# A change to a kernel

A Trainium2 kernel in raw Bass. Each change is traced through the code before it is run; then its result is given, and at the end why.

## The inputs

From the reference program:

~~~python
D_MODEL = 1024
BATCH = 1
SEQ = 2048
DEPTH = 1
DN_HEADS = 4
DN_HEAD_DIM = 128
DN_WIDTH = DN_HEADS * DN_HEAD_DIM
DN_CONV = 5
DN_CHUNK = 64
N_DIR = 2
SWA_Q_HEADS = 8
SWA_KV_HEADS = 2
SWA_HEAD_DIM = 64
SWA_WIDTH = SWA_Q_HEADS * SWA_HEAD_DIM
SWA_KV_WIDTH = SWA_KV_HEADS * SWA_HEAD_DIM
WINDOW = 128
BLOCK = 128
ROPE_THETA = 10000.0
EPS = 1e-6
MIX_WIDTH = DN_WIDTH + SWA_WIDTH
SPLITS = (DN_WIDTH, DN_WIDTH, DN_WIDTH, DN_WIDTH, N_DIR * DN_HEADS, N_DIR * DN_HEADS,
          SWA_WIDTH, SWA_KV_WIDTH, SWA_KV_WIDTH, SWA_WIDTH)
IN_WIDTH = 4 * DN_WIDTH + 2 * N_DIR * DN_HEADS + 2 * SWA_WIDTH + 2 * SWA_KV_WIDTH
CHUNK = 64
N_LEFT_CHUNKS = 8
BAND = (N_LEFT_CHUNKS + 1) * CHUNK
ATT_HEADS = 8
ATT_HEAD_DIM = 64
D_ATT = ATT_HEADS * ATT_HEAD_DIM
D_CONV = D_MODEL // 2
CONV_WIDTH = 3
MAX_REL = 128
N_REL = 2 * MAX_REL + 1
NEG_BIG = -1e30
IN_SIZES = (D_ATT, D_ATT, D_ATT, D_ATT, D_CONV, D_CONV, D_CONV, D_CONV, D_MODEL, D_MODEL)
IN_COLS = sum(IN_SIZES)
def setup_inputs(seed=0):
    out = dict(first_inputs(seed))
    for name, value in second_inputs(seed + 1).items():
        if name != "x":
            out[name + "_2"] = value
    return out
def setup_inputs(seed=0):
    import zlib
    import numpy as np
    out = dict(_drawn_inputs(seed))
    spreads = {}
    factors = {'norm_w': 3.812,
     'dn_out_norm_w': 19.309,
     'swa_q_norm_w': 8.0,
     'swa_k_norm_w': 8.0,
     'swa_sinks': 8.0,
     'rel_bias_2': 64.0,
     'conv_b_2': 64.0,
     'norm_g_2': 8.0,
     'w_att_out_2': 5.694}
    for name, (base, spread) in spreads.items():
        noise = np.random.default_rng([zlib.crc32(name.encode()), seed]).standard_normal(out[name].shape)
        drawn = base * np.exp(spread * noise) if base else spread * noise
        out[name] = __import__('jax').numpy.asarray(drawn.astype(out[name].dtype))
    for name, factor in factors.items():
        out[name] = (out[name] * factor).astype(out[name].dtype)
    return out
~~~

## The kernel

This version passes the check below. Parts that the changes do not touch are left out, as marked.

~~~python
from contextlib import ExitStack
import numpy as np
import concourse.bass as bass
from concourse import mybir
F32 = mybir.dt.float32
F32R = mybir.dt.float32r
BF16 = mybir.dt.bfloat16
I32 = mybir.dt.int32
ALU = mybir.AluOpType
ACT = mybir.ActivationFunctionType
AX_X = mybir.AxisListType.X
P = 128
SEQ = 2048
TILES = SEQ // P
# ... lines 15 to 17 left out
NCOL = 512
# ... lines 19 to 30 left out
HD = 64
# ... lines 32 to 35 left out
HUGE = 3e38
START = 1
# ... lines 38 to 40 left out
        self.nc, self.name, self.stack, self.used, self.last = nc, name, ExitStack(), [], last
# ... lines 42 to 54 left out
    def sb(self, name, shape, dt=F32):
        return self.stack.enter_context(self.nc.sbuf_tensor(f"{self.name}_{name}", shape, dt))
    def ps(self, name, shape):
        return self.stack.enter_context(self.nc.psum_tensor(f"{self.name}_{name}", shape, F32))
    def sem(self, name):
        self.used.append(self.nc.alloc_semaphore(f"{self.name}_{name}"))
        engines = (self.nc.gpsimd, self.nc.scalar, self.nc.vector, self.nc.tensor, self.nc.gpsimd)
        engines[len(self.used) % len(engines)].sem_inc(self.used[-1], START)
        return self.used[-1]
    def sems(self, name, n):
        return [self.sem(f"{name}{i}") for i in range(n)]
# ... lines 66 to 70 left out
        mm = nc.tensor.matmul(out, al, bh, start=False, stop=(last and i == n - 1))
    return mm
def keep_warm(nc, out, warm, n):
    for _ in range(n):
        nc.tensor.matmul(out, warm[:, 0:P], warm[:], start=True, stop=True)
# ... lines 76 to 86 left out
    raw = [c.sb(f"wraw{s}", [P, KT, P]) for s in range(2)]
    whi = [c.sb(f"whi{s}", [P, KT, P], F32R) for s in range(2)]
    wlo = [c.sb(f"wlo{s}", [P, KT, P], F32R) for s in range(2)]
# ... lines 90 to 93 left out
        mm = split_products(nc, out[:, at], [(whi[:, k, :], wlo[:, k, :], hi[:, k, at], lo[:, k, at])
                                             for k in range(KT)])
# ... lines 96 to 99 left out
    PAIRS = TILES // 2
    with Ctx(nc, "np", USED) as c:
        S = range(2)
        raw, whi, wlo = weight_tiles(c)
        wrow = c.sb("wrow", [P, DM])
        ident = c.sb("ident", [P, P])
# ... lines 106 to 121 left out
        turned = c.sems("turned", 2)
# ... lines 123 to 300 left out
            def turn(p):
                for e, t, s, at in rows_of(p):
                    pe.wait_ge(xs_ready[s], t // 4 + 1 + START)
                    pe.wait_ge(h_lo[e], p + START)
                    for k in range(KT):
                        part = slice(k * P, (k + 1) * P)
                        mm = nc.tensor.transpose(pt[e][:, part], xb[s][:, part], ident[:])
                    mm.then_inc(turned[e], 1)
# ... lines 309 to 348 left out
        S = range(2)
        raw = [c.sb(f"wraw{s}", [P, 2, WR]) for s in S]
        whi = c.sb("whi", [P, KT, WR], F32R)
        wlo = c.sb("wlo", [P, KT, WR], F32R)
        ob = [c.sb(f"ob{s}", [P, WR]) for s in S]
        ident = c.sb("ident", [P, P])
# ... lines 355 to 382 left out
        normed = c.sems("normed", 2)
# ... lines 384 to 611 left out
        whi = c.sb("whi", [P, KT, WIDTH], F32R)
        wlo = c.sb("wlo", [P, KT, WIDTH], F32R)
        ob = [c.sb(f"ob{s}", [P, WIDTH]) for s in range(2)]
        logits = c.sb("logits", [P, TILES, 2 * GATES])
        tri = c.sb("tri", [P, 3, P])
        bias = c.sb("bias", [P, GATES])
# ... lines 618 to 665 left out
            def store(t):
                sp.wait_ge(copied[t % 2], t // 2 + 1 + START)
                sp.dma_start(out[t], ob[t % 2][:]).then_inc(stored[t % 2], 16)
# ... lines 669 to 786 left out
def delta_scan(nc, consts, z_masks, t1_masks, pack, gates, o, warm):
# ... lines 788 to 795 left out
    with Ctx(nc, "ds", USED) as c:
        ident = c.sb("ident", [P, P])
# ... lines 798 to 803 left out
        gb = [[c.sb(f"gb{d}{b}", [P, GB, 4]) for b in B] for d in D]
# ... lines 805 to 811 left out
        t1 = [c.sb(f"t1{d}", [P, 4, HP]) for d in D]
# ... lines 813 to 819 left out
        ob = [c.sb(f"ob{d}", [P, W]) for d in D]
        state = [c.sb(f"state{d}", [P, 4, P]) for d in D]
        ps = [c.ps(f"ps{d}", [P, 4, W]) for d in D]
# ... lines 823 to 827 left out
        gate_in = [c.sems(f"gate_in{d}", 2) for d in D]
# ... lines 829 to 890 left out
            def load_gates(i, b, d):
                sp.dma_start(gb[d][b][:], gates[d, tile_of(d, i), :, 4 * GA:].rearrange(
                    "p (k h) -> p k h", h=4)).then_inc(gate_in[d][b], 16)
# ... lines 894 to 1000 left out
            def turn(k, b, n, d):
                dve.wait_ge(u_copied[d], k * NL + n + START)
                if d == 0:
                    ins = nc.vector.transpose(tt[d][:], u[d][b][:])
                else:
                    for g in B:
                        ins = nc.vector.transpose(tt[d][side(g, d)], u[d][b][at_half[g]])
                ins.then_inc(tt_done[d], 1)
# ... lines 1009 to 1035 left out
                def turns(n):
                    if more:
                        for d in D:
                            turn(i + 1, 1 - b, n, d)
# ... lines 1040 to 1209 left out
        def _(pe):
# ... lines 1211 to 1231 left out
            def level_u(k, n):
# ... lines 1233 to 1236 left out
                for h in range(4):
                    for d in D:
                        for g in B:
                            rows = side(g, d)
# ... lines 1241 to 1263 left out
            def last_x(k):
# ... lines 1265 to 1267 left out
                for h in range(4):
                    for d in D:
                        near, turned = at_half[d], side(d, d)
# ... lines 1271 to 1370 left out
def gates_rope(nc, raw, first_split, hi, lo, gate_out, consts, rows, norm_row, cos, sin, out, warm):
    NH = 10
    W = NH * HD
# ... lines 1374 to 1376 left out
    PAIRS = TILES // 2
    with Ctx(nc, "gr", USED) as c:
        S = range(2)
        whi = [first_split[0], c.sb("whi1", [P, KT, P], F32R)[:]]
        wlo = [first_split[1], c.sb("wlo1", [P, KT, P], F32R)[:]]
        ob = [c.sb(f"ob{s}", [P, NCOL]) for s in S]
        ident = c.sb("ident", [P, P])
# ... lines 1384 to 1389 left out
        st = [c.sb(f"st{s}", [P, 4, 2, NH]) for s in S]
# ... lines 1391 to 1414 left out
        scaled = c.sems("scaled", 2)
        turned = c.sems("turned", 2)
# ... lines 1417 to 1423 left out
        def _(sp):
# ... lines 1425 to 1438 left out
            def store(u):
                s = u % 2
                sp.wait_ge(copied[s], u // 2 + 1 + START)
                sp.dma_start(gate_out[u // 4, :, (u % 4) * NCOL:(u % 4 + 1) * NCOL], ob[s][:]).then_inc(stored[s], 16)
# ... lines 1443 to 1566 left out
        def _(act):
# ... lines 1568 to 1587 left out
            def copy_turned(t):
                s = t % 2
                act.wait_ge(turned[s], t // 2 + 1 + START)
                act.wait_ge(rope_stored, 16 * t + START)
                nc.scalar.copy(yt[:].rearrange("p a t -> p (a t)"), pt[s][:, 0:5 * P]).then_inc(turn_copied[s], 1)
                act.wait_ge(turn_copied[s], t // 2 + 1 + START)
                act.dma_start(out[t], yt[:]).then_inc(rope_stored, 16)
# ... lines 1595 to 1617 left out
        def _(pe):
            def unit(u):
# ... lines 1620 to 1625 left out
                split_products(nc, pp[s][:], [(whi[n % 2][:, k, :], wlo[n % 2][:, k, :], hi[:, k, at], lo[:, k, at])
                                              for k in range(KT)]).then_inc(product[s], 1)
            def turn(t):
                s = t % 2
                pe.wait_ge(scaled[s], t // 2 + 1 + START)
                pe.wait_ge(turn_copied[s], t // 2 + START)
                for a in range(5):
                    mm = nc.tensor.transpose(pt[s][:, a * P:(a + 1) * P], y[s][:, a, :], ident[:])
                mm.then_inc(turned[s], 1)
            keep_warm(nc, pp[0][:], warm, 4)
            for p in range(PAIRS):
                unit(2 * p)
                if p == 0:
                    pe.wait_ge(const_in, N_CONST + START)
                if p > 0:
                    turn(2 * p - 1)
# ... lines 1642 to 1648 stand in the diff
    first, end, ahead = span
    scale = float(HD) ** -0.5
# ... lines 1651 to 1656 stand in the diff
        sink = c.sb("sink", [P, 2, 8])
# ... lines 1658 to 1666 stand in the diff
        rd = [c.sb(f"rd{half}", [P, 2, P]) for half in S]
# ... lines 1668 to 1685 stand in the diff
        inverted = c.sems("inverted", 2)
        den_inv = c.sems("den_inv", 2)
        spread_done = c.sems("spread_done", 2)
        rd_copied = c.sems("rd_copied", 2)
        normed = c.sems("normed", 2)
        half_done = c.sems("half_done", 2)
        half_gated = c.sem("half_gated")
        if merge:
            merge_in = c.sem("merge_in")
            merge_w_in = c.sem("merge_w_in")
            merge_hi = c.sem("merge_hi")
            merge_lo = c.sem("merge_lo")
        gate_in = c.sems("gate_in", 2)
        stored = c.sems("stored", 2)
        bias_in = c.sems("bias_in", PAIRS)
        if later:
# ... lines 1702 to 1707 left out
            head_eps = c.sems("head_eps", 2)
            head_root = c.sem("head_root")
# ... lines 1710 to 1712 left out
        sinks = sink_rows is not None
        n_const = 1 + 2 * sinks
        bias_parts = 1 if sinks else PAIRS
        LD = load_tile.n_dma
        def wait(eng, sem, count):
            if count > 0:
                eng.wait_ge(sem, count + START)
        def span_of(t):
# ... lines 1721 to 1732 stand in the diff
            sp.dma_start(ident[:], consts[:, C_ID * P:(C_ID + 1) * P]).then_inc(const_in, 16)
            for part in range(bias_parts):
                load_bias(sp, bias, part).then_inc(bias_in[part], 16)
            if sinks:
                for a in range(2):
                    sp.dma_start(sink[:, a, :], sink_rows.to_broadcast([P, 8])).then_inc(const_in, 16)
            if later:
                w_out, delta_o, gate_rows, norm_row, ident_src = later.sources
                for s in S:
                    for d in range(2):
                        sp.dma_start(later.of[s][:, d, :], delta_o[d, s]).then_inc(delta_in[s], 16)
            with sp.Fori(1, TILES) as t:
                sp.wait_ge(tile_in, t * (LD * 16) + START)
                load_tile(sp, t, qr, kr, vr, tile_in)
            if merge:
                sp.dma_start(merge.raw[:, 0:4, :], merge.w_att[0]).then_inc(merge_w_in, 16)
                sp.dma_start(merge.raw[:, 4:8, :], merge.w_conv[0]).then_inc(merge_w_in, 16)
                sp.dma_start(merge.clo[:].bitcast(F32), merge.yconv.rearrange("m p t -> p m t")).then_inc(merge_in, 16)
                sp.wait_ge(merge_w_in, 32 + START)
                sp.wait_ge(merge_in, 16 + START)
            if later:
                sp.dma_start(later.raw[:], w_out).then_inc(raw_in, 16)
                sp.dma_start(later.wrow[:], norm_row.to_broadcast([P, P])).then_inc(row_const_in, 16)
                sp.dma_start(later.ident[:], ident_src[:, C_ID * P:(C_ID + 1) * P]).then_inc(row_const_in, 16)
                for s in S:
                    sp.dma_start(later.gate[s][:], gate_rows[s]).then_inc(row_const_in, 16)
# ... lines 1759 to 1762 left out
        if later:
            @block.gpsimd
            def _(pool):
                for s in S:
                    pool.wait_ge(delta_in[s], 32 + START)
                    of = later.of[s]
                    nc.gpsimd.tensor_tensor(of[:, 0, :], of[:, 0, :], of[:, 1, :], ALU.add).then_inc(both_summed[s], 1)
                    pool.wait_ge(both_summed[s], 1 + START)
# ... lines 1771 to 1849 stand in the diff
                        den_sum[half], 1)
                    dve.wait_ge(den_sum[half], t + 1 + START)
                nc.vector.reciprocal(den[s][:, 3, at], den[s][:, 0, at]).then_inc(inverted[half], 1)
                dve.wait_ge(inverted[half], t + 1 + START)
                wait(dve, spread_done[half], t)
                nc.vector.tensor_copy(rden[half][:].rearrange("p r (g d) -> p (r g) d", g=2),
                                      den[s][:, 3, at].unsqueeze(2).to_broadcast([P, 4, HD])).then_inc(den_inv[half], 1)
# ... lines 1857 to 1865 stand in the diff
                    dve.wait_ge(gate_in[s], 16 * u + 16 + START)
                    dve.wait_ge(half_done[half], t + 1 + START)
                    ins = nc.vector.tensor_tensor(ob[s][:, pair, :], ob[s][:, pair, :], gb[s][:, pair, :], ALU.mult)
                    ins.then_inc(normed[s] if half else half_gated, 1)
                elif half:
                    dve.wait_ge(half_done[half], t + 1 + START)
                    dve.sem_inc(normed[s], 1)
# ... lines 1873 to 1919 stand in the diff
                                     AX_X).then_inc(head_summed[s], 1)
                dve.wait_ge(head_summed[s], 1 + START)
                nc.vector.tensor_scalar(later.st[s][:, 1, :], later.st[s][:, 0, :], 1.0 / P, EPS, ALU.mult,
                                        ALU.add).then_inc(head_eps[s], 1)
            def round_off(i):
# ... lines 1925 to 1959 stand in the diff
                act.wait_ge(sink_diff[half], t + 1 + START)
                nc.scalar.activation(den[s][:, 2, at], den[s][:, 1, at], ACT.Exp).then_inc(sink_exp[half], 1)
# ... lines 1962 to 2015 stand in the diff
            return stack.enter_context(nc.sbuf_tensor(f"ahead_{name}", shape, dt))
        self.sources = w_out, delta_o, gate_rows, norm_row, consts
        self.raw = sb("raw", [P, KT, DM])
        self.whi = sb("whi", [P, KT, DM], F32R)
        self.wlo = sb("wlo", [P, KT, DM], F32R)
        self.of = [sb(f"of{s}", [P, 2, DN_W]) for s in range(2)]
        self.gate = [sb(f"gate{s}", [P, DN_W]) for s in range(2)]
        self.st = [sb(f"st{s}", [P, 4, 4]) for s in range(2)]
        self.wrow = sb("wrow", [P, P])
        self.ident = sb("ident", [P, P])
    PIECES = 16
    def piece(self, tile, i):
        half = slice((i % 2) * NCOL, (i % 2 + 1) * NCOL)
        return tile[:, i // 2, half]
def mix_output(nc, delta_o, sw_fm, gate_rows, gate_fm, ahead, x, out, warm):
    W = DN_W
    with Ctx(nc, "mo", USED) as c:
        S = range(2)
        ident, wrow, whi, wlo = ahead.ident, ahead.wrow, ahead.whi, ahead.wlo
        of, gate, st = ahead.of, ahead.gate, ahead.st
# ... lines 2036 to 2094 left out
        def _(dve):
            def rows(j, t):
# ... lines 2097 to 2175 left out
        def _(pe):
            def turn(j, t):
                i, s, u = of_pair(j, t)
                pe.wait_ge(m["gated"][s], u + 1 + START)
                pe.wait_ge(m["lo_ready"][s], u + START)
                for k in range(4):
                    mm = nc.tensor.transpose(pt[s][:, k * P:(k + 1) * P], mix[s][:, k * P:(k + 1) * P], ident[:])
                mm.then_inc(m["turned"][s], 1)
# ... lines 2184 to 2217 left out
def norm_combine(nc, name, x, norm_row, consts, chi, clo, later, w_first, w_raw, w_split, warm):
    PAIRS = TILES // 2
    with Ctx(nc, name, USED) as c:
        S = range(2)
# ... lines 2222 to 2224 left out
        ident = c.sb("ident", [P, P])
# ... lines 2226 to 2236 left out
        turned = c.sems("turned", 4)
# ... lines 2238 to 2256 left out
        def tile(n, e):
            return (TILES // 2) * (1 - n % 2) + 4 * e + n // 2
# ... lines 2259 to 2288 left out
        def _(act):
            def roots(n):
                q = n % 2
                for e in S:
# ... lines 2293 to 2295 left out
                    nc.scalar.activation(xs[s][:], xb[s][:], ACT.Square,
                                         accum_out=stat[q][:, 0, e:e + 1]).then_inc(sumsq[q], 1)
# ... lines 2298 to 2393 left out
STEPS = 7
# ... lines 2395 to 2401 left out
def project_second(nc, w_tiles, conv_w, consts, chi, clo, later, raw, w_split, qk, v_rows, z, yconv, sig, warm):
    KINDS = second_units()
    NU = len(KINDS)
# ... lines 2405 to 2419 left out
        S = range(2)
        t1 = c.sb("t1", [P, K4W, P])
        t2 = c.sb("t2", [P, K4W, P])
        whi = [w_split[0]] + [c.sb(f"whi{i}", [P, K4W, P], F32R)[:] for i in range(1, STEPS)]
        wlo = [w_split[1]] + [c.sb(f"wlo{i}", [P, K4W, P], F32R)[:] for i in range(1, STEPS)]
# ... lines 2425 to 2428 left out
        ob = [c.sb(f"ob{s}", [P, 2, NCOL]) for s in S]
# ... lines 2430 to 2433 left out
        ident = c.sb("ident", [P, P])
# ... lines 2435 to 2503 left out
            def store(b, u):
                R, j, what = UNITS[u]
                if what in PLAIN:
                    out, first = PLAIN[what]
                    m = 2 * (j - first) + COLS_OF[b]
                    at = slice(R * HALF + ROWS_OF[b] * NCOL, R * HALF + (ROWS_OF[b] + 1) * NCOL)
                    if what == "qk":
                        sp.wait_ge(added[b], u + 1 + START)
                    else:
                        sp.wait_ge(shaped[b], shapes(b, u) + 1 + START)
                    sp.dma_start(out[m, :, at], out_block(b)).then_inc(stored[b], 16)
# ... lines 2515 to 2819 left out
        def sb(name, shape, dt):
            return stack.enter_context(nc.sbuf_tensor(f"merge_{name}", shape, dt))
        self.yconv, self.w_att, self.w_conv = yconv, w_att, w_conv
        self.clo = sb("clo", [P, 4, SEQ], F32R)
        self.raw = sb("raw", [P, 8, P], F32)
        self.whi = sb("whi", [P, 8, P], F32R)
        self.wlo = sb("wlo", [P, 8, P], F32R)
class FinalAhead:
    def __init__(self, nc, stack, w_out):
        self.w_out = w_out
        self.raw = stack.enter_context(nc.sbuf_tensor("final_raw", [P, 3 * KT // 4, DM], F32))
def merge_branches(nc, att_fm, ahead, final, sig, out, warm):
    K4 = 4
    with Ctx(nc, "mb", USED) as c:
        S = range(2)
        G = range(GROUPS)
# ... lines 2836 to 2838 left out
        clo, raw, w_att, w_conv = ahead.clo, ahead.raw, ahead.w_att, ahead.w_conv
        whi = [ahead.whi, c.sb("whi1", [P, 2 * K4, P], F32R)]
        wlo = [ahead.wlo, c.sb("wlo1", [P, 2 * K4, P], F32R)]
# ... lines 2842 to 2995 left out
def final_output(nc, m_fm, ahead, x, norm_row, out, warm):
    with Ctx(nc, "fo", USED) as c:
        S = range(2)
        wrow = c.sb("wrow", [P, DM])
        raw3 = c.sb("raw3", [P, KT // 4, DM])
        whi = c.sb("whi", [P, KT, DM], F32R)
        wlo = c.sb("wlo", [P, KT, DM], F32R)
# ... lines 3003 to 3008 left out
        st = [c.sb(f"st{s}", [P, 4]) for s in S]
# ... lines 3010 to 3019 left out
        raw = [ahead.raw[:, at, :] for at in pieces[:3]] + [raw3[:]]
# ... lines 3021 to 3129 left out
def build(nc, d, out, scratch, stack, stage=lambda name: True):
    proj_fm = scratch("qkv_fm", [DN_TILES, P, SEQ])
    gate_rows = scratch("gate_rows", [TILES, P, 512])
    gate_fm = scratch("gate_fm", [4, P, SEQ])
# ... lines 3134 to 3139 left out
    warm = stack.enter_context(nc.sbuf_tensor("warm", [P, NCOL], BF16))
    if stage("dense1"):
        with nc.sbuf_tensor("h_hi", [P, KT, SEQ], F32R) as hi, nc.sbuf_tensor("h_lo", [P, KT, SEQ], F32R) as lo:
            norm_project(nc, d["x"], d["norm_w"], d["consts"], d["w_fm1"], d["conv1"], hi, lo, proj_fm, warm)
            with nc.sbuf_tensor("gate_raw", [P, KT, 512], F32) as gate_raw:
                rows_prepare(nc, d["w_rows1"], hi, lo, proj_rows, d["consts"], proj_fm, pack, warm, gate_raw[:],
                             d["w_gate1"][0])
                with nc.sbuf_tensor("gate_hi", [P, KT, P], F32R) as gate_hi, \
                        nc.sbuf_tensor("gate_lo", [P, KT, P], F32R) as gate_lo:
# ... lines 3149 to 3155 left out
    with ExitStack() as held:
        ahead = MixAhead(nc, held, d["w_out1"], delta_o, gate_rows, d["dn_norm"], d["consts"])
# ... lines 3158 to 3169 left out
    if stage("dense2"):
        with nc.sbuf_tensor("h2_hi", [P, N_COMB, 4, K4W, P], F32R) as chi, \
                nc.sbuf_tensor("h2_lo", [P, N_COMB, 4, K4W, P], F32R) as clo, \
                nc.sbuf_tensor("w2_raw", [P, 2, 2, K4W, P], F32) as w_raw, \
                nc.sbuf_tensor("w2_hi", [P, K4W, P], F32R) as w_hi, nc.sbuf_tensor("w2_lo", [P, K4W, P], F32R) as w_lo:
# ... lines 3175 to 3179 left out
    with ExitStack() as held:
        merge = MergeAhead(nc, held, yconv_fm, d["w_att2"], d["w_conv2"])
        if stage("ca"):
            chunk_attention(nc, d, qk_fm, v_rows, z_fm, att_fm, merge, warm)
        final = FinalAhead(nc, held, d["w_out2"])
        if stage("merge"):
            merge_branches(nc, att_fm, merge, final, sig_fm, m_fm, warm)
# ... lines 3187 to 3191 left out
def chunk_attention(nc, d, qk_fm, v_rows, z_fm, out, merge, warm):
    def load_tile(sp, t, qr, kr, vr, sem):
        at = bass.ds(t * P, P)
        sp.dma_start(qr[:, :, at], qk_fm[0:4, :, at].rearrange("m p t -> p m t")).then_inc(sem, 16)
        sp.dma_start(kr[:, :, at], qk_fm[4:8, :, at].rearrange("m p t -> p m t")).then_inc(sem, 16)
        sp.dma_start(vr[:, bass.ds(t, 1), :], v_rows[t].unsqueeze(1)).then_inc(sem, 16)
# ... lines 3198 to 3204 stand in the diff
        at = bass.ds(t * P, P)
        sp.dma_start(qr[:, :, at], rope_fm[t, :, 0:4, :]).then_inc(sem, 16)
        sp.dma_start(kr[:, :, at], rope_fm[t, :, 4:5, :]).then_inc(sem, 16)
        sp.dma_start(vr[:, bass.ds(t, 1), :], rows[t, :, SWV_AT:SWV_AT + P].unsqueeze(1)).then_inc(sem, 16)
# ... lines 3209 to 3215 stand in the diff
    w, w2 = a["w_in"][0], a["w_in_2"][0]
    nq = 3 * DN_W
    r = np.arange(P)
    low = r[:, None] <= r[None, :]
    big = np.float32(3e38)
    band = np.concatenate([np.where(r[None, :] >= r[:, None], 0, -big / 16), np.zeros((P, P)),
                           np.where(r[None, :] <= r[:, None], 0, -big / 16)], axis=1)
    consts = np.concatenate([np.eye(P), low, low.T, np.ones((P, P)), np.where(low, 0, -big),
# ... lines 3224 to 3232 left out
    inv_freq = np.float32(10000.0) ** (-np.arange(0, HD, 2, dtype=np.float32) / HD)
# ... lines 3234 to 3292 left out
~~~

## The check

Each version is built for the chip and then run in the instruction-level simulator with its race detector on. The run must end, and the outputs must be finite and agree with the reference within bounds. A version can fail by a data race, a semaphore race, a deadlock, NaN or inf, wrong values, a read of memory that it has not written, or a refusal by the build. The simulator fills memory that was never written with NaN and refuses most reads of bytes that still belong to an earlier tile. The race detector takes semaphore waits and drains, with what follows from them, as order. Queue order serves between TensorE's matmuls and transposes, except in the row-tile case below; on another engine it does not order a compute instruction's write after an earlier compute instruction's read, whatever the distance. It also counts as data races, when nothing orders them, two engines on one PSUM bank and 32-partition quadrant, reads included; two matmuls from different row tiles of one tiling mode into one bank and quadrant; and two Pool instructions in which different Q7 cores both read or both write the same 16 partitions, the cores being counted from each operand's start partition. A wait on an engine's compute instruction covers its earlier compute instructions. Most reads of SBUF or PSUM bytes last written under another tensor's name are refused, padding included.

## Change 1, to the kernel above

~~~diff
--- before.py
+++ after.py
@@ -1642,7 +1642,7 @@
                 unit(2 * p + 1)
                 turn(2 * p)
             turn(TILES - 1)
-def attention(nc, name, warm, n_warm, consts, load_tile, n_kt, bias_of, bias_shape, load_bias, sink_rows, lanes, shapes, span, out,
+def attention(nc, name, warm, n_warm, consts, load_tile, n_kt, bias_of, bias_shape, load_bias, sink_rows, lanes, shapes, span, deep, out,
               later=None, gate_fm=None, merge=None):
     key_tile, value_at = lanes
     nq, nk_tiles, vw = shapes
@@ -1651,6 +1651,11 @@
     S = range(2)
     G = range(2)
     PAIRS = 4
+    SLOTS = range(2 * deep)
+    GROUPS_OF = PAIRS // deep
+    NQ = TILES * GROUPS_OF
+    HALF_OF = 2 // deep
+    kp = n_kt * P
     with Ctx(nc, name, USED) as c:
         ident = c.sb("ident", [P, P])
         bias = c.sb("bias", bias_shape)
@@ -1658,9 +1663,9 @@
         qr = c.sb("qr", [P, nq, SEQ])
         kr = c.sb("kr", [P, nk_tiles, SEQ])
         vr = c.sb("vr", [P, TILES, vw])
-        neg = [c.sb(f"neg{g}", [P, n_kt * P]) for g in G]
-        pr = [[c.sb(f"pr{r}{g}", [P, n_kt * P]) for g in G] for r in S]
-        prt = [[c.sb(f"prt{r}{g}", [P, n_kt * P]) for g in G] for r in S]
+        neg = [c.sb(f"neg{k}", [P, kp]) for k in SLOTS]
+        pr = [[c.sb(f"pr{r}{k}", [P, kp]) for k in SLOTS] for r in S]
+        prt = [c.sb(f"prt{r}", [P, 2 * deep, kp]) for r in S]
         nmx = [c.sb(f"nmx{s}", [P, 8]) for s in S]
         den = [c.sb(f"den{s}", [P, 4, 8]) for s in S]
         rden = [c.sb(f"rden{half}", [P, 2, P]) for half in S]
@@ -1668,18 +1673,20 @@
         ob = [c.sb(f"ob{s}", [P, PAIRS, P]) for s in S]
         gb = [c.sb(f"gb{s}", [P, PAIRS, P]) for s in S] if gate_fm is not None else None
         bank = 512 if n_kt * P <= 512 else 1024
-        s_ps = [c.ps(f"s{g}", [P, bank]) for g in G]
-        t_ps = c.ps("t", [P, 1024])
-        o_ps = [c.ps(f"o{half}", [P, 4, P]) for half in S]
+        s_ps = [c.ps(f"s{k}", [P, bank]) for k in SLOTS]
+        t_ps = [c.ps(f"t{b}", [P, 4, P]) for b in range(3)]
+        o_ps = c.ps("o", [P, 4, P])
         const_in = c.sem("const_in")
         tile_in = c.sem("tile_in")
         scaled = c.sem("scaled")
-        scored = c.sems("scored", 2)
-        max_done = c.sems("max_done", 2)
-        exp_done = c.sems("exp_done", 2)
-        turned = c.sems("turned", 2)
-        pt_copied = c.sems("pt_copied", 2)
-        weighed = c.sems("weighed", 2)
+        scored = c.sems("scored", 2 * deep)
+        max_done = c.sems("max_done", 2 * deep)
+        exp_done = c.sems("exp_done", 2 * deep)
+        last_turned = c.sem("last_turned")
+        last_copied = c.sem("last_copied")
+        turned = c.sems("turned", 2 * deep)
+        pt_copied = c.sems("pt_copied", 2 * deep)
+        weighed = c.sems("weighed", 2 * deep)
         sink_diff = c.sems("sink_diff", 2)
         sink_exp = c.sems("sink_exp", 2)
         den_sum = c.sems("den_sum", 2)
@@ -1721,12 +1728,16 @@
             lo = max(0, t + ahead + 1 - n_kt)
             n = min(TILES, t + ahead + 1) - lo
             return t, t // 2, t % 2, lo, n, (n_kt - (t + ahead + 1 - lo)) * P
-        def program(tile, flush):
-            for t in range(TILES):
-                tile(span_of(t - 1) if t else None, span_of(t))
-            flush(span_of(TILES - 1))
-        def lagged(before, now, m, lag):
-            return (now, m - lag) if m >= lag else (before, m - lag + PAIRS)
+        def group(q):
+            return span_of(q // GROUPS_OF), deep * (q % GROUPS_OF)
+        def half_ending(q):
+            return (span_of(q // GROUPS_OF), (q % GROUPS_OF) // HALF_OF) if 0 <= q < NQ and (q + 1) % HALF_OF == 0 else None
+        def bank_of(q, k):
+            return k if n_kt > 4 else (2 * deep * q + k) % 3
+        def bank_before(q, k):
+            return (q - 1, k) if n_kt > 4 else divmod(2 * deep * q + k - 3, 2 * deep)
+        def last_tiles(q):
+            return max(0, q + 1 - GROUPS_OF * (4 - ahead)) if n_kt > 4 else 0
         @block.sync
         def _(sp):
             load_tile(sp, 0, qr, kr, vr, tile_in)
@@ -1771,79 +1782,81 @@
                     nc.gpsimd.tensor_tensor(of[:, 1, :], of[:, 0, :], of[:, 0, :], ALU.mult).then_inc(both_squared[s], 1)
         @block.tensor
         def _(pe):
-            keep_warm(nc, t_ps[:, 0:NCOL], warm, n_warm)
+            keep_warm(nc, t_ps[0][:].rearrange("p a q -> p (a q)"), warm, n_warm)
             pe.wait_ge(const_in, 16 * n_const + START)
-            def scores(now, m):
-                t, u, s, lo, n, b0 = now
-                M = PAIRS * t + m
-                if m == 0:
+            def scores(q):
+                (t, u, s, lo, n, b0), m0 = group(q)
+                if m0 == 0:
                     pe.wait_ge(tile_in, LD * 16 * min(TILES, t + ahead + 1) + START)
-                for g in G:
-                    wait(pe, max_done[g], M)
-                for a in range(0, n * P, 512):
-                    w = min(512, n * P - a)
+                for p in range(deep):
                     for g in G:
-                        rows = slice(HD * g, HD * g + HD)
-                        mm = nc.tensor.matmul(s_ps[g][:, a:a + w], qr[rows, m, t * P:(t + 1) * P],
-                                              kr[rows, key_tile(m), lo * P + a:lo * P + a + w], start=True, stop=True)
-                        if a + w == n * P:
-                            mm.then_inc(scored[g], 1)
-            def turn(now, m, g):
-                t, u, s, lo, n, b0 = now
-                M = PAIRS * t + m
-                pe.wait_ge(exp_done[g], M + 1 + START)
-                wait(pe, pt_copied[1 - g], M + g)
-                for a in range(n):
-                    mm = nc.tensor.transpose(t_ps[:, a * P:(a + 1) * P], pr[m % 2][g][:, a * P:(a + 1) * P], ident[:])
-                mm.then_inc(turned[g], 1)
-            def values(now, m):
-                t, u, s, lo, n, b0 = now
-                M = PAIRS * t + m
-                half = m // 2
-                for g in G:
-                    pe.wait_ge(pt_copied[g], M + 1 + START)
-                if m % 2 == 0:
-                    wait(pe, half_done[half], t)
-                for a in range(n):
+                        wait(pe, max_done[2 * p + g], q)
+                    m = m0 + p
+                    for a in range(0, n * P, 512):
+                        w = min(512, n * P - a)
+                        for g in G:
+                            rows = slice(HD * g, HD * g + HD)
+                            mm = nc.tensor.matmul(s_ps[2 * p + g][:, a:a + w], qr[rows, m, t * P:(t + 1) * P],
+                                                  kr[rows, key_tile(m), lo * P + a:lo * P + a + w], start=True, stop=True)
+                            if a + w == n * P:
+                                mm.then_inc(scored[2 * p + g], 1)
+            def turns(q):
+                (t, u, s, lo, n, b0), m0 = group(q)
+                for k in SLOTS:
+                    pe.wait_ge(exp_done[k], q + 1 + START)
+                    q1, k1 = bank_before(q, k)
+                    wait(pe, pt_copied[k1], q1 + 1)
+                    for a in range(min(n, 4)):
+                        mm = nc.tensor.transpose(t_ps[bank_of(q, k)][:, a, :], pr[q % 2][k][:, a * P:(a + 1) * P], ident[:])
+                    mm.then_inc(turned[k], 1)
+                if n > 4:
+                    wait(pe, last_copied, last_tiles(q) - 1)
+                    for k in SLOTS:
+                        mm = nc.tensor.transpose(t_ps[2][:, k, :], pr[q % 2][k][:, 4 * P:5 * P], ident[:])
+                    mm.then_inc(last_turned, 1)
+            def values(q):
+                (t, u, s, lo, n, b0), m0 = group(q)
+                half = m0 // 2
+                if half_ending(q):
+                    pe.wait_ge(rd_copied[half], t + 1 + START)
+                if m0 % 2 == 0:
+                    wait(pe, half_done[1 - half], t + half)
+                if n > 4:
+                    pe.wait_ge(last_copied, last_tiles(q) + START)
+                for p in range(deep):
                     for g in G:
-                        v0 = value_at(m, g)
-                        mm = nc.tensor.matmul(o_ps[half][HD * g:HD * g + HD, m % 2, :], vr[:, lo + a, v0:v0 + HD],
-                                              prt[m % 2][g][:, a * P:(a + 1) * P], start=(a == 0), stop=(a == n - 1))
-                        if a == n - 1:
-                            mm.then_inc(weighed[g], 1)
+                        pe.wait_ge(pt_copied[2 * p + g], q + 1 + START)
+                    for a in range(n):
+                        for g in G:
+                            k = 2 * p + g
+                            v0 = value_at(m0 + p, g)
+                            mm = nc.tensor.matmul(o_ps[HD * g:HD * g + HD, (m0 + p) % 2, :], vr[:, lo + a, v0:v0 + HD],
+                                                  prt[q % 2][:, k, a * P:(a + 1) * P], start=(a == 0), stop=(a == n - 1))
+                            if a == n - 1:
+                                mm.then_inc(weighed[k], 1)
             def spread(now, half):
                 t, u, s, lo, n, b0 = now
                 pe.wait_ge(den_inv[half], t + 1 + START)
+                wait(pe, half_done[1 - half], t + half)
                 for r in range(2):
-                    mm = nc.tensor.transpose(o_ps[half][:, 2 + r, :], rden[half][:, r, :], ident[:])
+                    mm = nc.tensor.transpose(o_ps[:, 2 + r, :], rden[half][:, r, :], ident[:])
                 mm.then_inc(spread_done[half], 1)
-            def behind(before, now, m):
-                t1, m1 = lagged(before, now, m, 1)
-                t2, m2 = lagged(before, now, m, 2)
-                if t1:
-                    turn(t1, m1, 0)
-                if t2:
-                    values(t2, m2)
-                if t1:
-                    turn(t1, m1, 1)
-                if t2 and m2 % 2:
-                    spread(t2, m2 // 2)
-            def tile(before, now):
-                for m in range(PAIRS):
-                    scores(now, m)
-                    behind(before, now, m)
-            def flush(last):
-                behind(last, None, 0)
-                values(last, PAIRS - 1)
-                spread(last, 1)
-            program(tile, flush)
+            for q in range(NQ + 2):
+                if q < NQ:
+                    scores(q)
+                if half_ending(q - 2):
+                    spread(*half_ending(q - 2))
+                if 1 <= q <= NQ:
+                    turns(q - 1)
+                if q >= 2:
+                    values(q - 2)
         @block.vector
         def _(dve):
             def denominators(now, half):
                 t, u, s, lo, n, b0 = now
                 at = slice(4 * half, 4 * half + 4)
-                for g in G:
-                    dve.wait_ge(exp_done[g], PAIRS * t + 2 * half + 2 + START)
+                for k in SLOTS:
+                    dve.wait_ge(exp_done[k], (GROUPS_OF * t + HALF_OF * (half + 1)) + START)
                 if sinks:
                     dve.wait_ge(sink_exp[half], t + 1 + START)
                     nc.vector.tensor_tensor(den[s][:, 0, at], den[s][:, 0, at], den[s][:, 2, at], ALU.add).then_inc(
@@ -1857,9 +1870,11 @@
             def finish(now, half):
                 t, u, s, lo, n, b0 = now
                 dve.wait_ge(rd_copied[half], t + 1 + START)
+                for k in SLOTS:
+                    dve.wait_ge(weighed[k], (GROUPS_OF * t + HALF_OF * (half + 1)) + START)
                 if half == 0:
                     wait(dve, stored[s], 16 * u)
-                nc.vector.tensor_tensor(ob[s][:, 2 * half:2 * half + 2, :], o_ps[half][:, 0:2, :], rd[half][:],
+                nc.vector.tensor_tensor(ob[s][:, 2 * half:2 * half + 2, :], o_ps[:, 0:2, :], rd[half][:],
                                         ALU.mult).then_inc(half_done[half], 1)
                 if gb is not None:
                     pair = slice(2 * half, 2 * half + 2)
@@ -1873,47 +1888,34 @@
             def sink_minus_max(now, half):
                 t, u, s, lo, n, b0 = now
                 at = slice(4 * half, 4 * half + 4)
-                for g in G:
-                    dve.wait_ge(max_done[g], PAIRS * t + 2 * half + 2 + START)
+                for k in SLOTS:
+                    dve.wait_ge(max_done[k], (GROUPS_OF * t + HALF_OF * (half + 1)) + START)
                 nc.vector.tensor_tensor(den[s][:, 1, at], nmx[s][:, at], sink[:, 0, at], ALU.add).then_inc(
                     sink_diff[half], 1)
-            def tile(before, now):
-                t, u, s, lo, n, b0 = now
-                for m in range(PAIRS):
-                    if before is None and not sinks:
-                        dve.wait_ge(bias_in[m], 16 + START)
-                        pair = slice(2 * m, 2 * m + 2)
-                        nc.vector.tensor_scalar(bias[:, pair, :], bias[:, pair, :], 1.0 / scale, None, ALU.mult).then_inc(
-                            scaled, 1)
-                        dve.wait_ge(scaled, m + 1 + START)
-                    for g in G:
-                        h = 2 * m + g
-                        M = PAIRS * t + m
-                        dve.wait_ge(scored[g], M + 1 + START)
-                        wait(dve, exp_done[g], M)
-                        nc.vector.tensor_tensor_reduce(neg[g][:, 0:n * P], s_ps[g][:, 0:n * P],
-                                                       bias_of(bias, h)[:, b0:b0 + n * P], -scale,
-                                                       sink[:, 1, h:h + 1] if sinks else HUGE, ALU.add, ALU.min,
-                                                       nmx[s][:, h:h + 1]).then_inc(max_done[g], 1)
-                        if h == 1 and before:
-                            finish(before, 0)
-                            denominators(before, 1)
-                        if h == 3 and sinks:
-                            sink_minus_max(now, 0)
-                        if h == 5:
-                            denominators(now, 0)
-                        if merge and t == 13 and h == 2:
-                            dve.wait_ge(merge_hi, 1 + START)
-                            nc.vector.tensor_tensor(merge.wlo[:], merge.raw[:], merge.whi[:].bitcast(F32),
-                                                    ALU.subtract).then_inc(merge_lo, 1)
-                        if h == 7 and before:
-                            finish(before, 1)
-                        if h == 7 and sinks:
-                            sink_minus_max(now, 1)
-                        if later and t in (2, 3) and h == 4:
-                            head_squares(t - 2)
-                        if later and t >= 8 and h in (2, 6):
-                            round_off(2 * (t - 8) + h // 4)
+            def scale_bias(m):
+                dve.wait_ge(bias_in[m], 16 + START)
+                pair = slice(2 * m, 2 * m + 2)
+                nc.vector.tensor_scalar(bias[:, pair, :], bias[:, pair, :], 1.0 / scale, None, ALU.mult).then_inc(
+                    scaled, 1)
+                dve.wait_ge(scaled, m + 1 + START)
+            def add_and_max(q, k):
+                (t, u, s, lo, n, b0), m0 = group(q)
+                h = 2 * m0 + k
+                dve.wait_ge(scored[k], q + 1 + START)
+                wait(dve, exp_done[k], q)
+                nc.vector.tensor_tensor_reduce(neg[k][:, 0:n * P], s_ps[k][:, 0:n * P],
+                                               bias_of(bias, h)[:, b0:b0 + n * P], -scale,
+                                               sink[:, 1, h:h + 1] if sinks else HUGE, ALU.add, ALU.min,
+                                               nmx[s][:, h:h + 1]).then_inc(max_done[k], 1)
+            def beside(t, h):
+                if merge and t == 13 and h == 2:
+                    dve.wait_ge(merge_hi, 1 + START)
+                    nc.vector.tensor_tensor(merge.wlo[:], merge.raw[:], merge.whi[:].bitcast(F32),
+                                            ALU.subtract).then_inc(merge_lo, 1)
+                if later and t in (2, 3) and h == 4:
+                    head_squares(t - 2)
+                if later and t >= 8 and h in (2, 6):
+                    round_off(2 * (t - 8) + h // 4)
             def head_squares(s):
                 dve.wait_ge(both_squared[s], 1 + START)
                 nc.vector.reduce_sum(later.st[s][:, 0, :], later.of[s][:, 1, :].rearrange("p (h d) -> p h d", h=4),
@@ -1925,35 +1927,50 @@
                 dve.wait_ge(raw_hi, i + 1 + START)
                 nc.vector.tensor_tensor(later.piece(later.wlo, i), later.piece(later.raw, i),
                                         later.piece(later.whi, i).bitcast(F32), ALU.subtract).then_inc(raw_lo, 1)
-            def flush(last):
-                finish(last, 0)
-                denominators(last, 1)
-                finish(last, 1)
             if sinks:
                 dve.wait_ge(const_in, 16 * n_const + START)
                 nc.vector.tensor_scalar(sink[:, 1, :], sink[:, 1, :], -1.0, None, ALU.mult).then_inc(scaled, 1)
                 dve.wait_ge(scaled, 1 + START)
                 dve.wait_ge(bias_in[0], 16 + START)
-            program(tile, flush)
+            for q in range(NQ + 3):
+                if q < GROUPS_OF and not sinks:
+                    scale_bias(q)
+                if half_ending(q - 3):
+                    finish(*half_ending(q - 3))
+                for k in SLOTS:
+                    if q < NQ:
+                        add_and_max(q, k)
+                    if k == 1 and half_ending(q - 1):
+                        denominators(*half_ending(q - 1))
+                    if q < NQ:
+                        beside(q // GROUPS_OF, 2 * deep * (q % GROUPS_OF) + k)
+                if sinks and half_ending(q):
+                    sink_minus_max(*half_ending(q))
         @block.scalar
         def _(act):
             act.wait_ge(const_in, 16 * n_const + START)
-            def exponent(now, m, g):
-                t, u, s, lo, n, b0 = now
-                M = PAIRS * t + m
-                h = 2 * m + g
-                act.wait_ge(max_done[g], M + 1 + START)
-                wait(act, turned[g], M - 1)
-                if h == 0:
-                    wait(act, normed[s], u)
-                nc.scalar.activation(pr[m % 2][g][:, 0:n * P], neg[g][:, 0:n * P], ACT.Exp, bias=nmx[s][:, h:h + 1],
-                                     scale=-1.0, accum_out=den[s][:, 0, h:h + 1]).then_inc(exp_done[g], 1)
-            def copy_turned(now, m, g):
-                t, u, s, lo, n, b0 = now
-                M = PAIRS * t + m
-                act.wait_ge(turned[g], M + 1 + START)
-                wait(act, weighed[g], M - 1)
-                nc.scalar.copy(prt[m % 2][g][:, 0:n * P], t_ps[:, 0:n * P]).then_inc(pt_copied[g], 1)
+            def exponent(q, k):
+                (t, u, s, lo, n, b0), m0 = group(q)
+                h = 2 * m0 + k
+                act.wait_ge(max_done[k], q + 1 + START)
+                wait(act, turned[k], q - 1)
+                wait(act, last_turned, last_tiles(q - 2))
+                if h % 4 == 0:
+                    wait(act, den_inv[h // 4], t - 1)
+                nc.scalar.activation(pr[q % 2][k][:, 0:n * P], neg[k][:, 0:n * P], ACT.Exp, bias=nmx[s][:, h:h + 1],
+                                     scale=-1.0, accum_out=den[s][:, 0, h:h + 1]).then_inc(exp_done[k], 1)
+            def copy_turned(q, k):
+                (t, u, s, lo, n, b0), m0 = group(q)
+                act.wait_ge(turned[k], q + 1 + START)
+                wait(act, weighed[k], q - 1)
+                w = min(n, 4)
+                nc.scalar.copy(prt[q % 2][:, k, 0:w * P].rearrange("p (a q) -> p a q", a=w),
+                               t_ps[bank_of(q, k)][:, 0:w, :]).then_inc(pt_copied[k], 1)
+            def copy_last(q):
+                act.wait_ge(last_turned, last_tiles(q) + START)
+                for k in SLOTS:
+                    wait(act, weighed[k], q - 1)
+                nc.scalar.copy(prt[q % 2][:, :, 4 * P:5 * P], t_ps[2][:, 0:2 * deep, :]).then_inc(last_copied, 1)
             def sink_exponent(now, half):
                 t, u, s, lo, n, b0 = now
                 at = slice(4 * half, 4 * half + 4)
@@ -1962,54 +1979,47 @@
             def copy_spread(now, half):
                 t, u, s, lo, n, b0 = now
                 act.wait_ge(spread_done[half], t + 1 + START)
-                nc.scalar.copy(rd[half][:], o_ps[half][:, 2:4, :]).then_inc(rd_copied[half], 1)
+                nc.scalar.copy(rd[half][:], o_ps[:, 2:4, :]).then_inc(rd_copied[half], 1)
             def store(now):
                 t, u, s, lo, n, b0 = now
                 act.wait_ge(normed[s], u + 1 + START)
                 act.dma_start(out[:, :, t * P:(t + 1) * P].rearrange("m p t -> p m t"), ob[s][:]).then_inc(
                     stored[s], 16)
-            def tile(before, now):
-                for m in range(PAIRS):
-                    which, mm = lagged(before, now, m, 1)
-                    if m == 0 and before:
-                        copy_spread(before, 0)
-                    if m == 2 and before:
-                        copy_spread(before, 1)
-                    for g in G:
-                        if which:
-                            copy_turned(which, mm, g)
-                        exponent(now, m, g)
-                        if m == 0 and g == 0 and gb is not None:
-                            t, u, s = now[0:3]
-                            act.dma_start(gb[s][:], gate_fm[:, :, t * P:(t + 1) * P].rearrange("m p t -> p m t")).then_inc(
-                                gate_in[s], 16)
-                        if m == 0 and g == 0 and sinks and before:
-                            sink_exponent(before, 1)
-                        if merge and now[0] == 12 and m == 2 and g == 1:
-                            act.wait_ge(merge_w_in, 32 + START)
-                            nc.scalar.copy(merge.whi[:], merge.raw[:]).then_inc(merge_hi, 1)
-                        if m == 2 and g == 0 and sinks:
-                            sink_exponent(now, 0)
-                    if m == 3 and before:
-                        store(before)
-                    if later and 7 <= now[0] < 15 and m in (1, 3):
-                        round_raw(2 * (now[0] - 7) + m // 2)
+            def load_gates(t):
+                s = t % 2
+                wait(act, normed[s], t // 2)
+                act.dma_start(gb[s][:], gate_fm[:, :, t * P:(t + 1) * P].rearrange("m p t -> p m t")).then_inc(gate_in[s], 16)
+            def beside(t, h):
+                if merge and t == 12 and h == 5:
+                    act.wait_ge(merge_w_in, 32 + START)
+                    nc.scalar.copy(merge.whi[:], merge.raw[:]).then_inc(merge_hi, 1)
+                if later and 7 <= t < 15 and h in (3, 7):
+                    round_raw(2 * (t - 7) + h // 4)
             def round_raw(i):
                 act.wait_ge(raw_in, 16 + START)
                 nc.scalar.copy(later.piece(later.whi, i), later.piece(later.raw, i)).then_inc(raw_hi, 1)
-            def flush(last):
-                copy_spread(last, 0)
-                for g in G:
-                    copy_turned(last, PAIRS - 1, g)
-                if sinks:
-                    sink_exponent(last, 1)
-                copy_spread(last, 1)
-                store(last)
-                if later:
-                    for s in S:
-                        act.wait_ge(head_eps[s], 1 + START)
-                        nc.scalar.activation(later.st[s][:, 2, :], later.st[s][:, 1, :], ACT.Sqrt).then_inc(head_root, 1)
-            program(tile, flush)
+            for q in range(NQ + 3):
+                if q < NQ and q % GROUPS_OF == 0 and gb is not None:
+                    load_gates(q // GROUPS_OF)
+                for k in SLOTS:
+                    if q < NQ:
+                        exponent(q, k)
+                    if k == 0 and half_ending(q - 2):
+                        copy_spread(*half_ending(q - 2))
+                    if 1 <= q <= NQ:
+                        copy_turned(q - 1, k)
+                    if q < NQ:
+                        beside(q // GROUPS_OF, 2 * deep * (q % GROUPS_OF) + k)
+                if 1 <= q <= NQ and last_tiles(q - 1) > last_tiles(q - 2):
+                    copy_last(q - 1)
+                if sinks and half_ending(q):
+                    sink_exponent(*half_ending(q))
+                if half_ending(q - 3) and half_ending(q - 3)[1]:
+                    store(half_ending(q - 3)[0])
+            if later:
+                for s in S:
+                    act.wait_ge(head_eps[s], 1 + START)
+                    nc.scalar.activation(later.st[s][:, 2, :], later.st[s][:, 1, :], ACT.Sqrt).then_inc(head_root, 1)
 class MixAhead:
     def __init__(self, nc, stack, w_out, delta_o, gate_rows, norm_row, consts):
         def sb(name, shape, dt=F32):
@@ -3198,7 +3208,7 @@
     load_tile.n_dma = 3
     attention(nc, "ca", warm, 8, d["consts"], load_tile, 5, lambda bias, h: bias[:, h, :], [P, 8, 5 * P],
               lambda sp, bias, m: sp.dma_start(bias[:, 2 * m:2 * m + 2, :], d["rel_bias"][:, 2 * m:2 * m + 2, :]), None,
-              (lambda m: m, lambda m, g: HD * (2 * m + g)), (4, 4, 512), (5, TILES - 1, 0), out,
+              (lambda m: m, lambda m, g: HD * (2 * m + g)), (4, 4, 512), (5, TILES - 1, 0), 1, out,
               gate_fm=z_fm, merge=merge)
 def window_attention(nc, d, rope_fm, rows, out, later, warm):
     def load_tile(sp, t, qr, kr, vr, sem):
@@ -3209,7 +3219,7 @@
     load_tile.n_dma = 3
     attention(nc, "wa", warm, 16, d["consts"], load_tile, 3, lambda bias, h: bias, [P, 3 * P],
               lambda sp, bias, m: sp.dma_start(bias[:], d["consts"][:, C_BAND * P:(C_BAND + 3) * P]), d["sinks"],
-              (lambda m: 0, lambda m, g: HD * g), (4, 1, P), (2, TILES - 2, 1), out,
+              (lambda m: 0, lambda m, g: HD * g), (4, 1, P), (2, TILES - 2, 1), 1, out,
               later)
 def host_layout(inputs):
     a = {k: np.asarray(v) for k, v in inputs.items()}
~~~

### Trace

1. The hunks, in order.
- Signature gains `deep`; both callers pass 1, so `SLOTS` = 0..1, `GROUPS_OF` = 4, `NQ` = 64, `HALF_OF` = 2, and q = 4t+m.
- Buffers: `neg`, `pr`, `prt` keep their sizes; `t_ps` becomes three one-bank tiles; `o_ps` becomes one bank for both halves; new `last_turned`, `last_copied`.
- Helpers `group`, `half_ending` (odd q), `bank_of`, `bank_before`, `last_tiles`.
- PE round q: `scores(q)`, `spread(q-2)`, `turns(q-1)`, `values(q-2)`.
- DVE round q: `finish(q-3)`, `add_and_max`, `denominators(q-1)` after k=1, `sink_minus_max(q)`.
- ACT round q: `load_gates`, `exponent`, `copy_spread(q-2)`, `copy_turned(q-1)`, `copy_last`, `sink_exponent(q)`, `store(q-3)`; `exponent` waits on `den_inv` instead of `normed`.

2. PSUM space. "ca": `bank` = 1024, so 2×2 + 3 + 1 = 8 banks. "wa": 2 + 3 + 1 = 6. Both fit. Each transpose and each `values` matmul output is 128 fp32 columns inside one bank.

3. Deadlock? Let Q be odd, a half end. DVE `denominators(Q)` in round Q+1 needs `exp_done` Q+1, given in ACT round Q, and `sink_exp` from the end of that round, which needs `sink_diff` from DVE round Q. PE `spread` in round Q+2 needs `den_inv` (DVE Q+1) and `half_done` of half end Q-2, finished at the start of DVE round Q+1. ACT `copy_spread` in round Q+2 follows `exponent(Q+2,0)`, which needs DVE round Q+2 and `scores(Q+2)`, both earlier. `values(Q)` waits `rd_copied` from that copy. `finish` in DVE round Q+3 needs PE round Q+2, the ACT copy of round Q+2 and, by tile, earlier `stored` and `gate_in` counts. `load_gates(t)` at round 4t waits `normed[s]` for tile t-2, finished in DVE round 4t-2. No edge points forwards in rounds. Last trip: Q=63, spread in PE round 65 (range 66), finish and store in round 66 (range 67). No cycle.

4. The shared `o_ps` bank. Sequence for half end Q: `values(Q-1)` (PE round Q+1), `spread` (Q+2), ACT `copy_spread`, `values(Q)`, DVE `finish`.
- `values(Q-1)` has `m0 % 2 == 0` and waits `half_done[1 - half]` at `t + half`: half 0, t=1 waits half_done[1] ≥ 1 (finish of tile 0 half 1); half 1, t=0 waits half_done[0] ≥ 1. The previous DVE read is covered.
- `copy_spread` waits `spread_done`, and matmuls complete in order (Trainium skill, "TensorE: Matmul & The Clock Gate"), so `values(Q-1)` is done too.
- `values(Q)` waits `rd_copied[half], t + 1`, so it does not collide with ACT.
- `finish` waits `rd_copied` and `weighed[k]` at Q+1.
- The next `copy_spread` follows a spread that waited on this finish.
Written bits: `spread` falls between two `values` calls, never inside a group. The g=0 and g=1 groups sit in partitions 0-63 and 64-127, different quadrants. A `start` clears bits, not data, so column block 0 survives. The bank is safe.

5. `rd[half]` rewrite. `copy_spread(t, half)` follows `spread_done`, whose spread waited on `half_done[1-half]`, a DVE instruction later than `finish(t-1, half)`. A wait covers earlier DVE instructions. Ordered. `rden` keeps `wait(dve, spread_done[half], t)`.

6. `t_ps` in "wa" (n ≤ 3). Bank (2q+k)%3; the previous user is index 2q+k-3. q=0,k=0: divmod(-3,2) = (-2,1), count -1, skipped. q=1,k=0: (-1,1), count 0, skipped; bank 2 is fresh. q=1,k=1: (0,0), `pt_copied[0]` ≥ 1, bank 0. q=63,k=0: (61,1), index 123, bank 0 in both. These copies are in earlier ACT rounds. `last_tiles` is 0 throughout. Correct.

7. `t_ps` in "ca". Bank k waits `pt_copied[k]` ≥ q. `ahead` = 0: n = 5 from t=4, q=16; `last_tiles(16)` = 1, `last_tiles(15)` = 0. `turns(17)` waits `last_copied` ≥ 1 before rewriting bank 2. `copy_last(16)` runs in round 17 since 1 > 0, waits `last_turned` ≥ 1 and `weighed` ≥ 15, which frees `prt[0]` from `values(14)`. `values(16)` waits `last_copied` ≥ 1. `exponent(18)` overwrites `pr[0]` after `last_turned` ≥ `last_tiles(16)` = 1. Destination `[:, :, 4P:5P]` is [P,2,P], as is the source. `copy_turned` and `copy_last` write disjoint columns. Counts agree.

8. `nmx[s]` rewrite. `add_and_max(q,k)` overwrites what `exponent(q-8,k)` read; `exp_done[k]` ≥ q covers it. The read by `sink_minus_max(t-2, half)` is on DVE: `denominators` waited `sink_exp`, which followed `sink_diff`. Covered.

9. `den[s]` rows, previously guarded by `normed[s]`.
- Row 0 written by `exponent`: at h=0 and h=4, `den_inv[h // 4]` ≥ t-1 means `denominators(t-2, half)` finished, including its add and reciprocal. h=1..3 come after the same wait on ACT. Covered.
- Row 1 written by `sink_minus_max(t)`, read by `sink_exponent(t-2)`: DVE waited `sink_exp` ≥ t-1 in `denominators(t-2)`.
- Row 2 written by `sink_exponent(t, half)`, read by the DVE add at t-2: ACT passed the `den_inv[half]` wait earlier in tile t.
- Row 3 written by `reciprocal` at t, read by the DVE `tensor_copy` at t-2: DVE waits `spread_done[half]` ≥ t-1 in `denominators(t-1)`, and that spread waited `den_inv` ≥ t-1. Covered through PE.

10. `gb`, `ob`. `load_gates(t)` waits `normed[s]` ≥ t//2, the last read of `gb[s]`. `ob[s]` waits `stored[s]` at 16u in half 0; half 1 comes later on DVE. `store(t)` in ACT round 4t+6 waits `normed` u+1.

11. Semaphore ambiguity. `gate_in[s]`: the load for tile t is issued after `normed` of t-2, which followed DVE's wait on the previous count, so one DMA is in flight. `stored[s]`: `store(t)` follows `finish(t)`, which waited on the earlier store. `normed[s]` gets one increment per tile from DVE; in "wa" it is `dve.sem_inc` after a `half_done` wait, unchanged. The wait counts on it are u and u+1, both single-source. `half_done`, `weighed`, `turned` each have one incrementing engine.

12. `pr`, `neg`, `s_ps`, `prt`. `exponent(q,k)` waits `turned[k]` ≥ q-1 (turn of q-2, same `pr` slot). `add_and_max` waits `exp_done[k]` ≥ q for `neg`. `scores(q)` waits `max_done` ≥ q. The two row tiles g write different `s_ps` tiles. `copy_turned(q,k)` waits `weighed[k]` ≥ q-1. All as needed.

13. Side work. `scale_bias(q)` for q = 0..3 precedes the first use of heads 2q, 2q+1. `merge_hi` comes at ACT q=50, needed at DVE q=53. `round_raw` at t, h=3 and 7 gives i = 2(t-7), +1, sixteen pieces; `round_off(i)` is a tile later. `keep_warm` writes 512 columns of `t_ps[0]`, on the PE queue ahead of the transposes. `bias_of(bias, h)` uses h = 2·m0+k, the old 2m+g.

14. Weighing. No certain fault was found. The riskiest new access is ACT's `copy_spread` read of the single `o_ps` bank between two `values` calls; `pe.wait_ge(rd_copied[half], t + 1 + START)` closes it on one side and `spread_done` on the other. A residual risk is a missed race, then the full eight-bank PSUM use in "ca". The version is expected to pass.

Verdict before the run: it passes the check (chance of passing: 82 in 100).

### Result

The version failed with a semaphore race.

~~~text
SemaphoreRace: Activation (I-18083) increments semaphore 175:wa_pt_copied0 from 2 to 3 and is not ordered after PE (I-15523)'s wait for it >= 2, which can be met by Pool (I-15358) (incremented it to 1) and also by this update: on hardware the wait may pass after either.
~~~

## Trying a fix

The Activation update takes `wa_pt_copied0` from 2 to 3: it is `copy_turned(1, 0)`. PE's wait for 2 is count 1 plus `START`, in `turns(1)` at k=1, where `bank_before(1, 1)` is (0, 0). Pool's update to 1 is the `START` increment. `turns(1)` gives `turned[0]` at k=0, before that wait, so the second copy may run early. Nothing orders it after Pool's update either: `weighed` is skipped, and no wait that it follows counts that update. The new `bank_before` wait for `n_kt` of 3 set this off. The wait on `pt_copied[1]` in `values(0)` shares the slip. Chaining each slot's copies in `copy_turned` mends both and keeps the three-bank rotation; "ca" is already chained through `turns`.

~~~diff
--- before.py
+++ after.py
@@ -1964,4 +1964,5 @@
                 act.wait_ge(turned[k], q + 1 + START)
                 wait(act, weighed[k], q - 1)
+                wait(act, pt_copied[k], q)
                 w = min(n, 4)
                 nc.scalar.copy(prt[q % 2][:, k, 0:w * P].rearrange("p (a q) -> p a q", a=w),
~~~

Each increment of `pt_copied[k]` now follows the completion of the one before it, so every increment a PE wait did not count comes after those it counted. The wait names a copy one round earlier on the same engine, so it adds no cycle, and q = 0 is skipped. No memory or semaphore is added. The remaining risk is a second fault hidden in the new rounds. Chance of passing: 85 in 100.

The patched version passed the check.

The run confirms that the chained copies end this race; the patched version was not run on a chip. It cures the order itself and undoes nothing of the change, but gives up ACT starting a slot's copy before that slot's last one has completed; in "ca" the wait repeats an order that `turns` gives. "Each increment" is too wide: at q = 0 nothing printed orders the copy after `START` in "wa". `values(0)` makes the same wait for 2 later in PE's order.

## Why change 1 failed

The rule: an increment that a wait did not count is safe if it is ordered after the wait, or after the increments that the wait counted. The message reports the first half, that the increment is not ordered after the wait; the patched run, which adds only an order between the increments, bears out the second. The original `turn` met it by waiting on `pt_copied[1 - g]` at `M + g`, ahead of the transposes that feed that semaphore's next increment.

By the code only the checker objects at the wait in `turns(1)`: just before it PE waits on `exp_done[1]` for `exponent(1, 1)`, which ACT queues behind `copy_turned(0, 0)`, and a wait on an engine's compute instruction covers its earlier compute instructions. The read of bank 0 that the wait guards is therefore done whichever update lets the wait pass (chip not run).

The trace in hindsight. Step 11 went wrong: "`half_done`, `weighed`, `turned` each have one incrementing engine." That is false. The printed `sem` adds a `START` increment to every semaphore from one of `gpsimd`, `scalar`, `vector` or `tensor`. The step's "both single-source" on `normed[s]` is false for the same reason. More to the point, the step never visited `pt_copied`.

Step 6 had the deciding numbers, and they recount correctly: "q=1,k=0: (-1,1), count 0, skipped" and "q=1,k=1: (0,0), `pt_copied[0]` ≥ 1". It closed with "Correct" after testing bank reuse only. Placing the skipped wait beside `act.wait_ge(turned[k], q + 1 + START)` in `copy_turned` shows that the second copy needs neither PE's wait nor a wait for the first copy. The patched version supplies the latter.

Of the two residual risks named in step 14, "a missed race" is what happened; the other, the eight PSUM banks in "ca", is unchanged in the patched version and was no fault.

To carry over. In a kernel whose semaphores get a start increment from another engine, a change that lets a producer run further ahead (more banks, skipped first waits) needs each wait on its semaphores checked: the producer's next increment must be ordered after that wait, or after the increments that the wait counts.
